# A change to a kernel

A Trainium2 kernel in raw Bass. Each change is traced through the code before it is run; then its result is given, and at the end why.

## The inputs

From the reference program:

~~~python
D_MODEL = 2048
BATCH = 1
SEQ = 256
DEPTH = 1
N_ATTN_HEADS = 8
HEAD_DIM = 128
ATTN_WIDTH = N_ATTN_HEADS * HEAD_DIM
POOL_WIDTH = D_MODEL - ATTN_WIDTH
POOL_WINDOWS = (2, 4, 8, 16)
N_POOL_GROUPS = len(POOL_WINDOWS)
POOL_GROUP_DIM = POOL_WIDTH // N_POOL_GROUPS
MIX_WIDTH = ATTN_WIDTH + POOL_WIDTH
IN_PROJ_WIDTH = 3 * ATTN_WIDTH + POOL_WIDTH
MOBA_BLOCK = 256
MOBA_TOPK = 3
Q_CHUNK = 32
ROT_DIM = HEAD_DIM // 4
ROPE_THETA = 500000.0
D_FF = 5632
EPS = 1e-6
NEG_INF = -1e30
MAX_POS_OFFSET = 1024
kernel_name = "hymba_moba_pool_macaron_layer"
_drawn_inputs = setup_inputs
def setup_inputs(seed: int = 0) -> dict:
    key = jax.random.key(seed)
    ks = jax.random.split(key, 20)
    f32 = jnp.float32
    def normal(k, shape, fan_in):
        return jax.random.normal(k, shape, f32) * (fan_in ** -0.5)
    def gain(k, shape):
        return 1.0 + 0.02 * jax.random.normal(k, shape, f32)
    x = jax.random.normal(ks[0], (BATCH, SEQ, D_MODEL), f32)
    offsets = jax.random.randint(ks[1], (BATCH, 1), 0, MAX_POS_OFFSET, dtype=jnp.int32)
    positions = (jnp.arange(SEQ, dtype=jnp.int32)[None, :] + offsets).astype(jnp.int32)
    return {
        "x": x,
        "positions": positions,
        "norm_ffn1": gain(ks[2], (DEPTH, D_MODEL)),
        "w1_gate": normal(ks[3], (DEPTH, D_MODEL, D_FF), D_MODEL),
        "w1_up": normal(ks[4], (DEPTH, D_MODEL, D_FF), D_MODEL),
        "w1_down": normal(ks[5], (DEPTH, D_FF, D_MODEL), D_FF),
        "norm_mix": gain(ks[6], (DEPTH, D_MODEL)),
        "w_in": normal(ks[7], (DEPTH, D_MODEL, IN_PROJ_WIDTH), D_MODEL),
        "pool_w": normal(ks[8], (DEPTH, N_POOL_GROUPS, POOL_GROUP_DIM, POOL_GROUP_DIM), POOL_GROUP_DIM),
        "pool_scale": 1.0 + 0.1 * jax.random.normal(ks[9], (DEPTH, POOL_WIDTH), f32),
        "w_out": normal(ks[10], (DEPTH, MIX_WIDTH, D_MODEL), MIX_WIDTH),
        "norm_ffn2": gain(ks[11], (DEPTH, D_MODEL)),
        "w2_gate": normal(ks[12], (DEPTH, D_MODEL, D_FF), D_MODEL),
        "w2_up": normal(ks[13], (DEPTH, D_MODEL, D_FF), D_MODEL),
        "w2_down": normal(ks[14], (DEPTH, D_FF, D_MODEL), D_FF),
        "norm_final": gain(ks[15], (D_MODEL,)),
    }
def setup_inputs(seed=0):
    import zlib
    import numpy as np
    out = dict(_drawn_inputs(seed))
    spreads = {}
    factors = {'norm_ffn1': 6.471, 'norm_mix': 5.027, 'norm_ffn2': 8.0, 'norm_final': 2.747}
    for name, (base, spread) in spreads.items():
        noise = np.random.default_rng([zlib.crc32(name.encode()), seed]).standard_normal(out[name].shape)
        drawn = base * np.exp(spread * noise) if base else spread * noise
        out[name] = __import__('jax').numpy.asarray(drawn.astype(out[name].dtype))
    for name, factor in factors.items():
        out[name] = (out[name] * factor).astype(out[name].dtype)
    return out
~~~

## The kernel

This version passes the check below. Parts that the changes do not touch are left out, as marked.

~~~python
from contextlib import ExitStack
import numpy as np
import concourse.bass as bass
from concourse import mybir
F32 = mybir.dt.float32
F32R = mybir.dt.float32r
I32 = mybir.dt.int32
ALU = mybir.AluOpType
ACT = mybir.ActivationFunctionType
AX_X = mybir.AxisListType.X
P = 128
D = 2048
S = 256
FF = 5632
HEADS = 8
HD = 128
AW = HEADS * HD
WINDOWS = (2, 4, 8, 16)
GROUPS = len(WINDOWS)
ROT = HD // 4
THETA = 500000.0
EPS = 1e-6
MASKED = -1e30
SCALE = HD ** -0.5
KT = D // P
FT = FF // P
SB = 4
QCOLS = SB * P
GATE_SBS = FF // QCOLS
PIECE_K = 2
SB_PIECES = KT // PIECE_K
GROUP_COLS = 2 * P
RAW_SLOTS = 4
SPLIT_SLOTS = 4
TURN = 2 * RAW_SLOTS
PIECE = PIECE_K * QCOLS
ROW_BLOCKS = D // QCOLS
BLOCK_PIECES = FT // PIECE_K
ROW_PIECES = ROW_BLOCKS * BLOCK_PIECES
GATE_TURNS = 2 * GATE_SBS * SB_PIECES // TURN
FFN_TURNS = GATE_TURNS + ROW_PIECES // TURN
MID_TURNS = 12
MID_TURN = FFN_TURNS
MID_PIECES = MID_TURNS * TURN
Q0, K0, Q1, K1, V0, V1, U0, U1, W0 = range(0, 72, 8)
V_BANKS = (6, 0)
U_PIECES = 4
U_GROUPS = (3, 2, 1, 0)
U_BANKS = (6, 0, 6, 0)
U_READ_AT = tuple(U0 + U_PIECES * (j + 1) + 3 for j in range(GROUPS))
NEAR_AT = {65: 1, 67: 0}
QK_BANKS = (4, 6, 0, 2)
ROTATE_AT = 12
SPREAD_AT, ROW_AT = 19, 24
W_BANKS = (4, 6, 4, 6)
W0_ORDER = (0, 1, 3, 2)
HEAD_STEP = 3
SCORES_AT, TURN_AT, VALUES_AT = 36, 39, 43
KEYS = ((0, P), (P, 3 * P))
POOL_HI_AT, POOL_LO_AT = 67, 68
GATE_BANK, UP_BANK = 0, 2
DOWN_BANKS = (0, 2, 0, 2)
X1_BANK, X2_BANK = 0, 2
TURN_AFTER, FEED_AT, SQUARE_AT, ADD_AT = 2, 6, 7, 3
TURN_H_AT, TURN_STEPS, ROUND_AT, SILU_AT = 4, 8, 12, 12
BLOCK_FEED_AT = 13
SQ = 32
TAIL_PIECES = 4
SCALED_BY_ACT = (slice(0, QCOLS), slice(QCOLS, 2 * QCOLS))
SCALED_BY_DVE = (slice(2 * QCOLS, 3 * QCOLS), slice(3 * QCOLS, D))
EARLY_MEAN_AT = 10
TWO_PI = 2 * np.pi
PI_A = 6.28125
PI_B = float(np.float32(np.round((TWO_PI - PI_A) * 2.0 ** 20) / 2.0 ** 20))
PI_C = float(np.float32(TWO_PI - PI_A - PI_B))
ROUND_MAGIC = 1.5 * 2.0 ** 23
PI_32 = float(np.nextafter(np.float32(np.pi), np.float32(0)))
def layer_kernel(nc, x, positions, norm_ffn1, w1_gate, w1_up, w1_down, norm_mix, w_in, pool_w,
                 pool_scale, w_out, norm_ffn2, w2_gate, w2_up, w2_down, norm_final,
                 c_ident, c_mask, c_ratio, c_freq, out):
    with ExitStack() as ctx:
        place = [(nc.sbuf_base + 31) // 32 * 32]
        def at(name, shape, dt, offset=None):
            size = 4
            for n in shape[1:]:
                size *= n
            if offset is None:
                offset = place[0]
                place[0] += (size + 31) // 32 * 32
            return nc.alloc_sbuf_tensor_at(name, shape, dt, offset=offset)
# ... lines 91 to 99 left out
        r_row = at("r_row", [P, S], F32)
        ones = at("ones", [P, P], F32)
        ident = at("ident", [P, P], F32)
        gains = at("gains", [P, 3 * KT + 8], F32)
# ... lines 104 to 136 left out
        diag = at("diag", [P, 2, P], F32)
# ... lines 138 to 141 left out
        banks = ctx.enter_context(nc.psum_tensor("banks", [P, 8, 512], F32))
        def sem(name):
            return ctx.enter_context(nc.semaphore(name))
# ... lines 145 to 180 left out
        row_ready = sem("row_ready")
# ... lines 182 to 188 left out
        qk_scaled = sem("qk_scaled")
# ... lines 190 to 195 left out
        pooled_hi_groups = sem("pooled_hi_groups")
        pooled_lo_groups = sem("pooled_lo_groups")
        pool_mixed = sem("pool_mixed")
        pool_mix_hi = sem("pool_mix_hi")
        pool_mix_ready = sem("pool_mix_ready")
# ... lines 201 to 213 left out
        out_stored = sem("out_stored")
        ffns = [
            dict(gate=w1_gate, up=w1_up, down=w1_down, turn=0, sb=0, norm=0, added=0),
            dict(gate=w2_gate, up=w2_up, down=w2_down, turn=FFN_TURNS + MID_TURNS, sb=GATE_SBS,
                 norm=2, added=4 * ROW_BLOCKS),
        ]
        W_ADDED = 2 * ROW_BLOCKS
        def paired(bank):
            return banks[:, bank:bank + 2, :].rearrange("p b (k q) -> p (b k) q", k=2)
        block = ctx.enter_context(nc.Block())
        @block.sync
        def _(sp):
            def load(dst, src, turn, c, wait=True):
                if wait:
                    sp.wait_ge(lo_ready, turn * TURN + 2 * c - 2 * RAW_SLOTS + 2)
                sp.dma_start(dst, src).then_inc(raw_landed[c % RAW_SLOTS], 16)
            def load_wide(w, kc, col, turn, c, wait=True):
                load(raw[:, c % RAW_SLOTS, :].rearrange("p (t n) -> p t n", n=QCOLS),
                     w[kc * 4 * P:(kc + 1) * 4 * P, bass.ds(col, QCOLS)]
                     .rearrange("(t p) n -> p t n", p=P), turn, c, wait)
            def load_group(g, half, c):
                load(raw[:, c % RAW_SLOTS, :].rearrange("p (t n) -> p t n", n=GROUP_COLS),
                     w_in[half * 8 * P:(half + 1) * 8 * P,
                          3 * AW + g * GROUP_COLS:3 * AW + (g + 1) * GROUP_COLS]
                     .rearrange("(t p) n -> p t n", p=P), MID_TURN, c)
            def load_gate_up(f, i):
                turn = f["turn"] + 2 * i
                for c in range(8):
                    load_wide(f["gate"] if c < 4 else f["up"], c % 4, i * QCOLS, turn, c)
            def load_start():
                def x_pair(j):
                    sp.dma_start(xr[:, :, 2 * j * P:2 * (j + 1) * P],
                                 x[:, 2 * j * P:2 * (j + 1) * P]
                                 .rearrange("(t p) n -> p t n", p=P)).then_inc(x_landed[j], 16)
                def half_chunk(p):
                    sp.dma_start(raw[:, p // 2, p % 2 * PIECE:(p % 2 + 1) * PIECE]
                                 .rearrange("p (t n) -> p t n", n=QCOLS),
                                 w1_gate[2 * p * P:2 * (p + 1) * P, 0:QCOLS]
                                 .rearrange("(t p) n -> p t n", p=P))\
                      .then_inc((half_landed, raw_landed)[p % 2][p // 2], 16)
# ... lines 254 to 269 left out
            def load_down(f):
                turn = f["turn"] + GATE_TURNS
                for c in range(ROW_PIECES // 2):
                    if f["turn"] and c == 10:
                        sp.wait_ge(piece_used, turn * TURN)
                        sp.dma_start(out_gain[:, :], norm_final.rearrange("(o d) -> o d", o=1)
                                     .broadcast_to((P, D))).then_inc(out_gain_landed, 16)
                    load_wide(f["down"], c % (FT // 4), c // (FT // 4) * QCOLS, turn, c)
# ... lines 278 to 306 left out
        def _(pe):
            def multiply(turn, p, bank, tiles, width, operand):
                s = p % SPLIT_SLOTS
                pe.wait_ge(lo_ready, turn * TURN + p + 1)
                for b in range(width // P):
# ... lines 312 to 316 left out
                    for j, k in enumerate(tiles):
                        mm = pe.matmul(banks[:, bank + b, 0:S], w_lo[:, s, cols[j]],
                                       operand[:, k, 0:S], start=False, stop=k == KT - 1,
                                       skip_group_check=True)
                mm.then_inc(piece_used, 1)
            def rows_of(t, s, bank, operand, tiles, first, last):
                dst = banks[:, bank + t, :]
                hi, lo = slice(t * P, (t + 1) * P), slice(S + t * P, S + (t + 1) * P)
                for j, k in enumerate(tiles):
                    w = slice(j * QCOLS, (j + 1) * QCOLS)
                    pe.matmul(dst, operand[:, k, hi], w_hi[:, s, w], start=k == first, stop=False)
                    pe.matmul(dst, operand[:, k, lo], w_hi[:, s, w], start=False, stop=False)
                    mm = pe.matmul(dst, operand[:, k, hi], w_lo[:, s, w], start=False,
                                   stop=k == last)
                return mm
            def multiply_rows(turn, p, bank, operand, tiles, first, last):
                pe.wait_ge(lo_ready, turn * TURN + p + 1)
                for t in range(2):
                    mm = rows_of(t, p % SPLIT_SLOTS, bank, operand, tiles, first, last)
                mm.then_inc(piece_used, 1)
            def first_piece():
                for k in range(2):
# ... lines 339 to 345 left out
                    for t in range(2):
# ... lines 347 to 350 left out
                        mm = pe.matmul(dst, act[:, k, hi], w_lo[:, 0, w], start=False, stop=False)
                mm.then_inc(piece_used, 1)
            def turn_pair(pair):
                pe.wait_ge(x_landed[pair], 16)
                if pair >= 4:
                    pe.wait_ge(act_ready, 2 * (pair - 4) + 2)
                for i in range(2):
                    for t in range(2):
                        mm = pe.transpose(banks[:, 4 + pair % 4, i * S + t * P:i * S + (t + 1) * P],
                                          xr[:, t, (2 * pair + i) * P:(2 * pair + i + 1) * P],
                                          ident[:, :])
                mm.then_inc(x_turned, 1)
            def keep_busy(n):
                for _ in range(n):
                    pe.matmul(banks[:, 3, 0:P], ones[:, :], ones[:, :], start=True, stop=True)
            def turn_block(bank, added):
                pe.wait_ge(block_added, added)
                for kk in range(4):
                    for t in range(2):
                        mm = pe.transpose(paired(bank)[:, kk, t * P:(t + 1) * P],
                                          xr[:, t, (12 + kk) * P:(13 + kk) * P],
                                          ident[:, :])
                mm.then_inc(x_turned, 1)
            def gate_up(f, i, first):
                turn, fi = f["turn"] + 2 * i, f["sb"] + i
# ... lines 376 to 399 left out
            def down(f):
                turn, sb = f["turn"] + GATE_TURNS, f["sb"] + GATE_SBS
                for p in range(ROW_PIECES):
# ... lines 403 to 413 left out
                    if f["turn"] == 0 or p < ROW_PIECES - TAIL_PIECES:
                        multiply_rows(turn, p, bank, h, tiles, 0, FT - 1)
                    else:
                        pe.wait_ge(lo_ready, turn * TURN + p + 1)
                        mm = rows_of(0, p % SPLIT_SLOTS, bank, h, tiles, 0, FT - 1)
                if f["turn"]:
                    mm.then_inc(tail_half, 1)
                    for p in range(ROW_PIECES - TAIL_PIECES, ROW_PIECES):
                        n = p % BLOCK_PIECES
                        mm = rows_of(1, p % SPLIT_SLOTS, DOWN_BANKS[3], h, (2 * n, 2 * n + 1), 0,
                                     FT - 1)
                    mm.then_inc(tail_half, 1)
            def head_scores(hd):
                if hd == 0:
                    pe.wait_ge(row_ready, 1)
                pe.wait_ge(qk_ready, 2 if hd < 4 else 4)
                if hd >= 2:
                    pe.wait_ge(scores_masked, hd - 1)
                for t, (a, b) in enumerate(KEYS):
                    mm = pe.matmul(banks[:, 4 + hd % 2, a:b], qk[:, hd, t * P:(t + 1) * P],
                                   qk[:, HEADS + hd, 0:b - a], start=True, stop=True)
                mm.then_inc(scores_ready, 1)
            def head_turn(hd):
                pe.wait_ge(probs_ready, hd + 1)
                if hd == 0:
                    pe.wait_ge(qk_scaled, 4)
                else:
                    pe.wait_ge(probsT_ready, hd)
                for j in range(3):
                    mm = pe.transpose(banks[:, 2, j * P:(j + 1) * P],
                                      probs[:, hd % 2, j * P:(j + 1) * P], ident[:, :])
                mm.then_inc(probs_turned, 1)
            def head_values(hd):
                pe.wait_ge(probsT_ready, hd + 1)
                pe.wait_ge(v_ready, 2 if hd < 4 else 4)
                if hd >= 1:
                    pe.wait_ge(attn_ready, hd)
                d = slice(hd * HD, (hd + 1) * HD)
                pe.matmul(banks[:, 3, 0:S], v[:, 0, d], probsT[:, hd % 2, 0:S],
                          start=True, stop=False, skip_group_check=True)
                pe.matmul(banks[:, 3, P:S], v[:, 1, d], probsT[:, hd % 2, S:S + P],
                          start=False, stop=True, skip_group_check=True).then_inc(values_ready, 1)
            def mix_groups(gs, done):
                pe.wait_ge(done, 2)
                pe.wait_ge(u_read, 4)
                pe.wait_ge(attn_ready, HEADS)
                if gs[0] == 0:
                    pe.wait_ge(pool_mix_ready, 4)
                for g in gs:
                    for db in range(2):
                        for c in range(2):
                            mm = pe.matmul(banks[:, 2 * (g % 2) + db, 0:S],
                                           pool_w_sb[:, g, c, db * P:(db + 1) * P],
                                           u[:, 2 * g + c, :], start=c == 0, stop=c == 1)
                        mm.then_inc(pool_mixed, 1)
            def spread_r():
                pe.wait_ge(diag_ready, 1)
                pe.wait_ge(ones_ready, 1)
                pe.wait_ge(qk_scaled, 1)
                for t in range(2):
                    mm = pe.matmul(banks[:, 4, t * P:(t + 1) * P], ones[:, :], diag[:, t, :],
                                   start=True, stop=True)
                mm.then_inc(row_turned, 1)
            def middle():
                for p in range(MID_PIECES):
                    if p < V0:
                        s, n = p // 8, p % 8
                        if p == Q1:
                            pe.wait_ge(act_ready, 2 * KT)
                        if s == 0:
                            pe.wait_ge(act_ready, KT + PIECE_K * (n + 1))
                        multiply_rows(MID_TURN, p, QK_BANKS[s], act, (2 * n, 2 * n + 1), 0, KT - 1)
                        if p == TURN_AFTER:
                            turn_block(X1_BANK, 8)
                        if p == SPREAD_AT:
                            spread_r()
                    elif p < U0:
                        vb, n = (p - V0) // 8, p % 8
                        if n == 0:
                            pe.wait_ge(qk_scaled, 2 + vb)
                        multiply_rows(MID_TURN, p, V_BANKS[vb], act, (2 * n, 2 * n + 1), 0, KT - 1)
                    elif p < W0:
                        j, n = (p - U0) // U_PIECES, p % U_PIECES
                        if n == 0 and j < 2:
                            pe.wait_ge(v_ready, 2 * j + 2)
                        elif n == 0:
                            pe.wait_ge(u_read, j - 1)
                        multiply(MID_TURN, p, U_BANKS[j], range(4 * n, 4 * n + 4), GROUP_COLS, act)
                    else:
                        nb, n = (p - W0) // 8, p % 8
                        if n == 0:
                            if nb == 0:
                                pe.wait_ge(scores_masked, HEADS)
                            elif nb == 1:
                                pe.wait_ge(u_read, 3)
                            else:
                                pe.wait_ge(block_added, W_ADDED + 2 * (nb - 1))
                        k = 4 * W0_ORDER[n // 2] + PIECE_K * (n % 2)
                        if nb == 0:
                            if k < 8:
                                pe.wait_ge(attn_ready, k + 2)
                            else:
                                pe.wait_ge(pool_mix_ready, (k - 12 if k >= 12 else k - 4) + 2)
                        multiply_rows(MID_TURN, p, W_BANKS[nb], h, (k, k + 1), 0, 11)
                    if (p - SCORES_AT) % HEAD_STEP == 0 and 0 <= (p - SCORES_AT) // HEAD_STEP < HEADS:
                        head_scores((p - SCORES_AT) // HEAD_STEP)
                    if (p - TURN_AT) % HEAD_STEP == 0 and 0 <= (p - TURN_AT) // HEAD_STEP < HEADS:
                        head_turn((p - TURN_AT) // HEAD_STEP)
                    if (p - VALUES_AT) % HEAD_STEP == 0 and 0 <= (p - VALUES_AT) // HEAD_STEP < HEADS:
                        head_values((p - VALUES_AT) // HEAD_STEP)
                    if p == POOL_HI_AT:
                        mix_groups((2, 3), pooled_hi_groups)
                    if p == POOL_LO_AT:
                        mix_groups((0, 1), pooled_lo_groups)
            pe.wait_ge(ones_ready, 1)
            keep_busy(4)
            pe.wait_ge(first_const_landed, 16 * 2)
            pe.transpose(banks[:, 7, 0:KT], first_gain_rows[:, :],
                         ident[0:KT, 0:KT]).then_inc(gains_turned, 1)
            keep_busy(4)
            turn_pair(0)
            keep_busy(4)
            for f in ffns:
                gate_up(f, 0, True)
                with pe.Fori(1, GATE_SBS) as i:
                    gate_up(f, i, False)
# ... lines 540 to 543 left out
        def _(act_e):
            def round_piece(turn, p, n, width, fresh=False):
                s = p % SPLIT_SLOTS
                if fresh and p < SB_PIECES:
                    act_e.wait_ge((half_landed, raw_landed)[p % 2][p // 2], 16)
                elif p % 2 == 0:
                    act_e.wait_ge(raw_landed[(p // 2) % RAW_SLOTS], (turn + p // TURN + 1) * 16)
                if not (fresh and p < SPLIT_SLOTS):
                    act_e.wait_ge(piece_used, turn * TURN + p - SPLIT_SLOTS + 1)
                off = p % 2 * PIECE
                act_e.activation(w_hi[:, s, :], raw[:, (p // 2) % RAW_SLOTS, off:off + PIECE],
                                 ACT.Copy).then_inc(hi_ready, 1)
            def round_first_tile(k):
                act_e.wait_ge((first_tile_landed, half_landed[0])[k], 16)
                act_e.activation(w_hi[:, 0, k * QCOLS:(k + 1) * QCOLS],
                                 raw[:, 0, k * QCOLS:(k + 1) * QCOLS],
                                 ACT.Copy).then_inc((first_tile_hi, hi_ready)[k], 1)
            def feed_tile(norm, k, src):
                act_e.activation(act[:, k, 0:S], src, ACT.Copy,
                                 scale=gains[:, norm * KT + k:norm * KT + k + 1])\
                     .then_inc(act_hi_ready, 1)
            def feed_block(norm, nb):
                act_e.wait_ge(block_turned, 3 * (norm - 1) + nb + 1)
                for kk in range(4):
                    feed_tile(norm, 4 * nb + kk, x_block[:, kk, :])
            def feed_last(norm, bank):
                act_e.wait_ge(x_turned, 8 + norm)
                for kk in range(4):
                    feed_tile(norm, 12 + kk, paired(bank)[:, kk, :])
            def square_block(norm, nb):
                count = 2 * ROW_BLOCKS * norm + 2 * nb
                for t in range(2):
                    if count + t >= 2:
                        act_e.wait_ge(block_squared, count + t - 1)
                    act_e.activation(gu[:, t, :], xr[:, t, nb * QCOLS:(nb + 1) * QCOLS], ACT.Square,
                                     accum_out=block_sums[:, t, nb:nb + 1]).then_inc(block_squared, 1)
            def square_roots(norm):
                act_e.wait_ge(meansq_ready, norm + 1)
                act_e.activation(col_tmp[:, 0, :], r_col[:, :], ACT.Sqrt).then_inc(roots_ready, 1)
            def scale_rows(s):
                act_e.wait_ge(piece_used, MID_TURN * TURN + 8 * (s + 1))
                act_e.wait_ge(r_ready, 2)
                if s == 0:
                    act_e.wait_ge(block_squared, 4 * ROW_BLOCKS)
                else:
                    act_e.wait_ge(qk_ready, s)
                for t in range(2):
                    ins = act_e.activation(gu[:, t, :], banks[:, QK_BANKS[s] + t, :], ACT.Copy,
                                           scale=r_col[:, t:t + 1])
                ins.then_inc(qk_scaled, 1)
            def silu(turn, f, first):
                act_e.wait_ge(piece_used, (turn + 1) * TURN)
                if first:
                    act_e.wait_ge(r_ready, f["norm"] + 1)
                    act_e.wait_ge(block_squared, 2 * ROW_BLOCKS * (f["norm"] + 1))
                for t in range(2):
                    ins = act_e.activation(gu[:, t, :], banks[:, GATE_BANK + t, :], ACT.Silu,
                                           scale=r_col[:, t:t + 1])
                ins.then_inc(silu_ready, 1)
            def round_h(n, k, src):
                act_e.wait_ge(h_turned, n + 1)
                act_e.activation(h[:, bass.ds(k, SB), 0:S],
                                 src[:, :, :], ACT.Copy).then_inc(h_hi_ready, 1)
            def gate_up(f, i, first):
                turn, fi = f["turn"] + 2 * i, f["sb"] + i
# ... lines 609 to 652 left out
            def last_rows(t):
# ... lines 654 to 665 left out
                for cols in SCALED_BY_ACT:
                    act_e.activation(out_rows[:, t, cols], out_rows[:, t, cols], ACT.Copy,
                                     scale=r_col[:, t:t + 1]).then_inc(row_scaled_act, 1)
            def middle():
                for p in range(MID_PIECES):
# ... lines 671 to 695 left out
                    if p in (V1 + 3, U0 + 3):
# ... lines 697 to 699 left out
                        for t in range(2):
                            act_e.activation(v[:, t, vb * QCOLS:(vb + 1) * QCOLS],
                                             banks[:, V_BANKS[vb] + t, :], ACT.Copy,
                                             scale=r_col[:, t:t + 1]).then_inc(v_ready, 1)
                    if p in U_READ_AT:
                        j = U_READ_AT.index(p)
                        g, b = U_GROUPS[j], U_BANKS[j]
                        act_e.wait_ge(piece_used, MID_TURN * TURN + U0 + U_PIECES * (j + 1))
                        act_e.activation(u[:, 2 * g:2 * g + 2, :], banks[:, b:b + 2, S:2 * S],
                                         ACT.Copy).then_inc(half_copied, 1)
                    hd = (p - SCORES_AT - 5) // HEAD_STEP
                    if (p - SCORES_AT - 5) % HEAD_STEP == 0 and 0 <= hd < HEADS:
                        act_e.wait_ge(negmax_ready, hd + 1)
                        for t, (a, b) in enumerate(KEYS):
                            row = probs[:, hd % 2, a:b]
                            act_e.activation(row, row, ACT.Exp, bias=negmax[:, hd % 2, t:t + 1],
                                             accum_out=rowsum[:, hd % 2, t:t + 1])\
                                 .then_inc(exp_ready, 1)
                    hd = (p - TURN_AT - 4) // HEAD_STEP
                    if (p - TURN_AT - 4) % HEAD_STEP == 0 and 0 <= hd < HEADS:
                        act_e.wait_ge(probs_turned, hd + 1)
                        if hd >= 2:
                            act_e.wait_ge(values_ready, hd - 1)
                        act_e.activation(probsT[:, hd % 2, :], banks[:, 2, 0:3 * P],
                                         ACT.Copy).then_inc(probsT_ready, 1)
                    hd = (p - VALUES_AT - 4) // HEAD_STEP
                    if (p - VALUES_AT - 4) % HEAD_STEP == 0 and 0 <= hd < HEADS:
                        act_e.wait_ge(values_ready, hd + 1)
                        act_e.activation(h[:, hd, 0:S], banks[:, 3, 0:S],
                                         ACT.Copy).then_inc(attn_hi_ready, 1)
                    if p in (POOL_HI_AT + 4, POOL_LO_AT + 4):
                        gs = (2, 3) if p == POOL_HI_AT + 4 else (0, 1)
                        for j, g in enumerate(gs):
                            for db in range(2):
                                act_e.wait_ge(pool_mixed, (4 if gs[0] == 0 else 0) + 2 * j + db + 1)
                                act_e.activation(h[:, HEADS + 2 * g + db, 0:S],
                                                 banks[:, 2 * (g % 2) + db, 0:S], ACT.Copy,
                                                 scale=gains[:, 3 * KT + 2 * g + db:3 * KT + 2 * g + db + 1])\
                                     .then_inc(pool_mix_hi, 1)
                    if p >= W0 + 8:
                        nb = (p - W0) // 8
                        if p % 8 == SQUARE_AT:
                            feed_block(2, nb - 1)
                            act_e.wait_ge(block_added, W_ADDED + 2 * nb)
                            square_block(2, nb - 1)
            act_e.dma_start(first_gain_rows[:, :], norm_ffn1.rearrange("l (k p) -> (l k) p", p=P))\
                 .then_inc(first_const_landed, 16)
            for f in ffns:
                gate_up(f, 0, True)
                with act_e.Fori(1, GATE_SBS) as i:
                    gate_up(f, i, False)
# ... lines 751 to 756 left out
        def _(dve):
            def split_piece(turn, p):
                s = p % SPLIT_SLOTS
                dve.wait_ge(hi_ready, turn * TURN + p + 1)
                off = p % 2 * PIECE
                dve.tensor_tensor(w_lo[:, s, :], raw[:, (p // 2) % RAW_SLOTS, off:off + PIECE],
                                  w_hi[:, s, :].bitcast(F32), ALU.subtract).then_inc(lo_ready, 1)
            def split_first_tile(k):
                dve.wait_ge((first_tile_hi, hi_ready)[k], 1)
                w = slice(k * QCOLS, (k + 1) * QCOLS)
                dve.tensor_tensor(w_lo[:, 0, w], raw[:, 0, w], w_hi[:, 0, w].bitcast(F32),
                                  ALU.subtract).then_inc((first_tile_ready, lo_ready)[k], 1)
            def feed_pair(norm, k, srcs):
                dve.wait_ge(act_hi_ready, norm * KT + k + 2)
                for j, src in enumerate(srcs):
                    dve.scalar_tensor_tensor(
                        act[:, k + j, S:2 * S], src, gains[:, norm * KT + k + j:norm * KT + k + j + 1],
                        act[:, k + j, 0:S].bitcast(F32), ALU.mult, ALU.subtract).then_inc(act_ready, 1)
            def feed_block(norm, nb):
                for kk in (0, 2):
                    feed_pair(norm, 4 * nb + kk, [x_block[:, kk + j, :] for j in range(2)])
            def feed_last(norm, bank):
                for kk in (0, 2):
                    feed_pair(norm, 12 + kk, [paired(bank)[:, kk + j, :] for j in range(2)])
            def turn_squares(dst, src, first, count):
                for m in range(first, first + count):
                    i, j = m // SB, m % SB
                    rows, cols = slice(j * SQ, (j + 1) * SQ), slice(i * SQ, (i + 1) * SQ)
                    ins = dve.transpose(
                        dst[cols, :, :].rearrange("p k (t q) -> p k t q", t=2)[:, :, :, rows],
                        src[rows, :, :].rearrange("p t (k q) -> p k t q", k=SB)[:, :, :, cols])
                return ins
            def turn_block(nb, added, step, steps):
                dve.wait_ge(block_added, added)
                ins = turn_squares(x_block, xr[:, :, nb * QCOLS:(nb + 1) * QCOLS],
                                   16 // steps * step, 16 // steps)
                if step == steps - 1:
                    ins.then_inc(block_turned, 1)
            def mean_square(norm):
                dve.wait_ge(block_squared, 2 * ROW_BLOCKS * (norm + 1))
                dve.tensor_reduce(col_tmp[:, 1, :], block_sums[:, :, :], AX_X, ALU.add)\
                   .then_inc(sums_added, 1)
                dve.wait_ge(sums_added, norm + 1)
                dve.tensor_scalar(r_col[:, :], col_tmp[:, 1, :], 1.0 / D, EPS, ALU.mult,
                                  ALU.add).then_inc(meansq_ready, 1)
            newton_steps = [0]
            def step(ins):
                newton_steps[0] += 1
                ins.then_inc(newton_step, 1)
                dve.wait_ge(newton_step, newton_steps[0])
            def inverse_root(n, cols):
                dve.wait_ge(roots_ready, n)
                ms, y, tmp = r_col[:, cols], col_tmp[:, 0, cols], col_tmp[:, 1, cols]
                step(dve.reciprocal(y, y))
                step(dve.tensor_tensor(tmp, y, y, ALU.mult))
                step(dve.scalar_tensor_tensor(tmp, tmp, -0.5, ms, ALU.mult, ALU.mult))
                dve.scalar_tensor_tensor(ms, tmp, 1.5, y, ALU.add, ALU.mult).then_inc(r_ready, 1)
                dve.wait_ge(r_ready, n)
            def across(row, n):
                return row.unsqueeze(1).to_broadcast([row.shape[0], n, S])
            def product(n, turn):
                dve.wait_ge(piece_used, turn * TURN)
                dve.wait_ge(silu_ready, n + 1)
                for t in range(2):
                    ins = dve.scalar_tensor_tensor(gu[:, t, :], banks[:, UP_BANK + t, :],
                                                   r_col[:, t:t + 1], gu[:, t, :], ALU.mult, ALU.mult)
                ins.then_inc(product_ready, 1)
            def turn_h(n, dst, step):
                dve.wait_ge(product_ready, n + 1)
                ins = turn_squares(dst, gu, 2 * step, 2)
                if step == TURN_STEPS - 1:
                    ins.then_inc(h_turned, 1)
            def split_h(n, k, src):
                dve.wait_ge(h_hi_ready, n + 1)
                dve.tensor_tensor(h[:, bass.ds(k, SB), S:2 * S],
                                  src[:, :, :],
                                  h[:, bass.ds(k, SB), 0:S].bitcast(F32),
                                  ALU.subtract).then_inc(h_ready, 1)
            def add_block(nb, bank, weight, used):
                dve.wait_ge(piece_used, used)
                for t in range(2):
                    row = xr[:, t, nb * QCOLS:(nb + 1) * QCOLS]
                    dve.scalar_tensor_tensor(row, banks[:, bank + t, :], weight, row,
                                             ALU.mult, ALU.add).then_inc(block_added, 1)
# ... lines 841 to 890 left out
            def begin_mean():
                dve.wait_ge(block_squared, 2 * ROW_BLOCKS * 3 + 2 * ROW_BLOCKS - 2)
                dve.tensor_reduce(col_tmp[:, 1, :], block_sums[:, :, 0:ROW_BLOCKS - 1], AX_X,
                                  ALU.add).then_inc(sums_added, 1)
                dve.wait_ge(sums_added, 4)
                dve.tensor_scalar(early_mean[:, :], col_tmp[:, 1, :], 1.0 / D, EPS, ALU.mult,
                                  ALU.add).then_inc(mean_begun, 1)
            def gain_block(nb):
                dve.wait_ge(out_gain_landed, 16)
                dve.wait_ge(block_added, ffns[1]["added"] + 2 * nb + 2)
                cols = slice(nb * QCOLS, (nb + 1) * QCOLS)
                for t in range(2):
                    dve.tensor_tensor(out_rows[:, t, cols], xr[:, t, cols], out_gain[:, cols],
                                      ALU.mult).then_inc(block_gained, 1)
# ... lines 905 to 926 left out
                def step(ins):
                    n[0] += 1
                    ins.then_inc(trig_step, 1)
                    dve.wait_ge(trig_step, n[0])
# ... lines 931 to 944 left out
            def rotate(s):
                dve.wait_ge(qk_scaled, s + 1)
                if s == 0:
                    dve.wait_ge(trig_ready, 1)
# ... lines 949 to 960 left out
            def turn_qk(s, step):
                dve.wait_ge(rope_step, 4 * s + 4)
                k = QK_TILES[s]
                first = 3 * step
                ins = turn_squares(qk[:, k:k + SB, :], gu, first, min(3, 16 - first))
                if first + 3 >= 16:
                    ins.then_inc(qk_ready, 1)
            near_steps = [0]
            def near_window(g):
                def step(ins):
                    near_steps[0] += 1
                    ins.then_inc(window_step, 1)
                    dve.wait_ge(window_step, near_steps[0])
                dve.wait_ge(u_ready, U_GROUPS.index(g) + 1)
                dve.wait_ge(pooled_hi_groups, 2)
                own = u[:, 2 * g:2 * g + 2, :]
                cur = own
# ... lines 978 to 987 left out
                dve.scalar_tensor_tensor(own, cur, 1.0 / WINDOWS[g], own, ALU.mult,
                                         ALU.subtract).then_inc(pooled_lo_groups, 1)
            def middle():
                for p in range(MID_PIECES):
# ... lines 992 to 999 left out
                    if p == 11:
# ... lines 1001 to 1005 left out
                        for t in range(2):
                            ins = dve.tensor_scalar(diag[:, t, :], ident[:, :], r_col[:, t:t + 1], None,
                                                    ALU.mult)
                        ins.then_inc(diag_ready, 1)
                    if ROTATE_AT <= p < ROTATE_AT + 32:
                        blk, step = (p - ROTATE_AT) // 8, (p - ROTATE_AT) % 8
                        if step == 0:
                            rotate(blk)
                        elif step < 7:
                            turn_qk(blk, step - 1)
                    if p == ROW_AT:
                        dve.wait_ge(row_turned, 1)
                        dve.tensor_copy(r_row[:, :], banks[:, 4, 0:S]).then_inc(row_ready, 1)
                    if p in U_READ_AT:
                        j = U_READ_AT.index(p)
                        g, b = U_GROUPS[j], U_BANKS[j]
                        us = u[:, 2 * g:2 * g + 2, :]
                        dve.wait_ge(half_copied, 1 + j)
                        dve.tensor_tensor(us, banks[:, b:b + 2, 0:S], us, ALU.add)\
                           .then_inc(u_read, 1)
                        dve.wait_ge(u_read, 1 + j)
                        dve.wait_ge(row_ready, 1)
                        dve.tensor_tensor(us, us, across(r_row[:, :], 2),
                                          ALU.mult).then_inc(u_ready, 1)
                    if p in NEAR_AT:
                        near_window(NEAR_AT[p])
                    hd = (p - SCORES_AT - 4) // HEAD_STEP
                    if (p - SCORES_AT - 4) % HEAD_STEP == 0 and 0 <= hd < HEADS:
                        if hd >= 2:
# ... lines 1035 to 1046 left out
                    if (p - SCORES_AT - 5) % HEAD_STEP == 0 and 0 <= hd < HEADS:
# ... lines 1048 to 1050 left out
                        dve.wait_ge(rowinv_ready, hd + 1)
                        for t, (a, b) in enumerate(KEYS):
                            row = probs[:, hd % 2, a:b]
                            ins = dve.tensor_scalar(row, row, rowinv[:, hd % 2, t:t + 1], None,
                                                    ALU.mult)
                        ins.then_inc(probs_ready, 1)
                    hd = (p - VALUES_AT - 5) // HEAD_STEP
                    if (p - VALUES_AT - 5) % HEAD_STEP == 0 and 0 <= hd < HEADS:
                        dve.wait_ge(attn_hi_ready, hd + 1)
                        dve.tensor_tensor(h[:, hd, S:2 * S], banks[:, 3, 0:S],
                                          h[:, hd, 0:S].bitcast(F32),
                                          ALU.subtract).then_inc(attn_ready, 1)
                    if p in (POOL_HI_AT + 4, POOL_LO_AT + 4):
                        gs = (2, 3) if p == POOL_HI_AT + 4 else (0, 1)
                        for j, g in enumerate(gs):
                            for db in range(2):
                                k = HEADS + 2 * g + db
                                dve.wait_ge(pool_mix_hi, (4 if gs[0] == 0 else 0) + 2 * j + db + 1)
                                dve.scalar_tensor_tensor(
                                    h[:, k, S:2 * S], banks[:, 2 * (g % 2) + db, 0:S],
                                    gains[:, 3 * KT + 2 * g + db:3 * KT + 2 * g + db + 1],
                                    h[:, k, 0:S].bitcast(F32), ALU.mult,
                                    ALU.subtract).then_inc(pool_mix_ready, 1)
                    if p >= W0 + 8:
                        nb = (p - W0) // 8
                        if p % 8 == ADD_AT:
                            add_block(nb - 1, W_BANKS[nb - 1], 1.0, MID_TURN * TURN + W0 + 8 * nb)
                        if 0 <= p % 8 - ADD_AT < 4:
                            turn_block(nb - 1, W_ADDED + 2 * nb, p % 8 - ADD_AT, 4)
                        if p % 8 == SQUARE_AT:
                            feed_block(2, nb - 1)
            dve.memset(ones[:, :], 1.0).then_inc(ones_ready, 1)
            dve.wait_ge(gains_turned, 1)
            dve.tensor_copy(gains[:, 0:KT], banks[:, 7, 0:KT]).then_inc(gains_ready, 1)
            for f in ffns:
                gate_up(f, 0, True)
                with dve.Fori(1, GATE_SBS) as i:
                    gate_up(f, i, False)
# ... lines 1089 to 1094 left out
        def _(pool):
            def far_windows():
                n = [0]
                def step(ins):
                    n[0] += 1
                    ins.then_inc(pool_step, 1)
                    pool.wait_ge(pool_step, n[0])
                for g in (3, 2):
                    pool.wait_ge(u_ready, U_GROUPS.index(g) + 1)
                    own = u[:, 2 * g:2 * g + 2, :]
                    cur = own
                    for j in range(g + 1):
                        d = 2 ** j
                        nxt = window[:, j % 2, :, :]
                        pool.tensor_copy(nxt[:, :, 0:d], cur[:, :, 0:d])
                        step(pool.tensor_tensor(nxt[:, :, d:S], cur[:, :, d:S], cur[:, :, 0:S - d],
                                                ALU.add))
                        cur = nxt
                    step(pool.tensor_tensor(cur[:, :, 0:16], cur[:, :, 0:16],
                                            ratio[:, g, :].unsqueeze(1).to_broadcast([P, 2, 16]),
                                            ALU.mult))
                    step(pool.tensor_scalar(cur, cur, 1.0 / WINDOWS[g], None, ALU.mult))
                    pool.tensor_tensor(own, cur, own, ALU.subtract).then_inc(pooled_hi_groups, 1)
            pool.wait_ge(qk_ready, 4)
            far_windows()
TRIG_STEPS = 11
QK_TILES = (0, HEADS, SB, HEADS + SB)
_INS = ["x", "positions", "norm_ffn1", "w1_gate", "w1_up", "w1_down", "norm_mix", "w_in", "pool_w",
        "pool_scale", "w_out", "norm_ffn2", "w2_gate", "w2_up", "w2_down", "norm_final"]
_DROP_LEAD = {"x", "w1_gate", "w1_up", "w1_down", "w_in", "pool_w", "w_out", "w2_gate", "w2_up",
# ... lines 1125 to 1140 left out
def build(nc, args):
    layer_kernel(nc, **args)
def kernel(**inputs):
# ... lines 1144 to 1150 left out
    for name, a in named.items():
        arrays[f"in_{name}"] = a
        ap = nc.dram_tensor(f"in_{name}", a.shape, _mybir.dt.from_np(a.dtype),
                            kind="ExternalInput").ap()
        args[name] = ap[0] if name in _DROP_LEAD else ap
    o = nc.dram_tensor("out_0", (1, S, D), _mybir.dt.float32, kind="ExternalOutput").ap()
# ... lines 1157 to 1161 left out
~~~

## The check

Each version is built for the chip and then run in the instruction-level simulator with its race detector on. The run must end, and the outputs must be finite and agree with the reference within bounds. A version can fail by a data race, a semaphore race, a deadlock, NaN or inf, wrong values, a read of memory that it has not written, or a refusal by the build. The simulator fills memory that was never written with NaN and refuses most reads of bytes that still belong to an earlier tile.

## Change 1, to the kernel above

~~~diff
--- before.py
+++ after.py
@@ -51,13 +51,14 @@
 NEAR_AT = {65: 1, 67: 0}
 QK_BANKS = (4, 6, 0, 2)
 ROTATE_AT = 12
-SPREAD_AT, ROW_AT = 19, 24
+ROW_AT = 40
 W_BANKS = (4, 6, 4, 6)
 W0_ORDER = (0, 1, 3, 2)
 HEAD_STEP = 3
-SCORES_AT, TURN_AT, VALUES_AT = 36, 39, 43
+SCORES_AT, TURN_AT, VALUES_AT = 36, 39, 42
 KEYS = ((0, P), (P, 3 * P))
-POOL_HI_AT, POOL_LO_AT = 67, 68
+MIX_AT, MIXED_AT = 67, 71
+MIX_GROUPS = (2, 3, 0, 1)
 GATE_BANK, UP_BANK = 0, 2
 DOWN_BANKS = (0, 2, 0, 2)
 X1_BANK, X2_BANK = 0, 2
@@ -220,6 +221,8 @@
         W_ADDED = 2 * ROW_BLOCKS
         def paired(bank):
             return banks[:, bank:bank + 2, :].rearrange("p b (k q) -> p (b k) q", k=2)
+        def mixed_sums(g, db):
+            return banks[:, g, db * S:(db + 1) * S]
         block = ctx.enter_context(nc.Block())
         @block.sync
         def _(sp):
@@ -424,8 +427,6 @@
                                      FT - 1)
                     mm.then_inc(tail_half, 1)
             def head_scores(hd):
-                if hd == 0:
-                    pe.wait_ge(row_ready, 1)
                 pe.wait_ge(qk_ready, 2 if hd < 4 else 4)
                 if hd >= 2:
                     pe.wait_ge(scores_masked, hd - 1)
@@ -448,30 +449,31 @@
                 pe.wait_ge(v_ready, 2 if hd < 4 else 4)
                 if hd >= 1:
                     pe.wait_ge(attn_ready, hd)
+                else:
+                    pe.wait_ge(row_ready, 1)
                 d = slice(hd * HD, (hd + 1) * HD)
                 pe.matmul(banks[:, 3, 0:S], v[:, 0, d], probsT[:, hd % 2, 0:S],
                           start=True, stop=False, skip_group_check=True)
                 pe.matmul(banks[:, 3, P:S], v[:, 1, d], probsT[:, hd % 2, S:S + P],
                           start=False, stop=True, skip_group_check=True).then_inc(values_ready, 1)
-            def mix_groups(gs, done):
-                pe.wait_ge(done, 2)
+            def mix_groups():
                 pe.wait_ge(u_read, 4)
                 pe.wait_ge(attn_ready, HEADS)
-                if gs[0] == 0:
-                    pe.wait_ge(pool_mix_ready, 4)
-                for g in gs:
+                for g in MIX_GROUPS:
+                    pe.wait_ge(pooled_hi_groups if g >= 2 else pooled_lo_groups, 2)
                     for db in range(2):
                         for c in range(2):
-                            mm = pe.matmul(banks[:, 2 * (g % 2) + db, 0:S],
+                            mm = pe.matmul(mixed_sums(g, db),
                                            pool_w_sb[:, g, c, db * P:(db + 1) * P],
-                                           u[:, 2 * g + c, :], start=c == 0, stop=c == 1)
+                                           u[:, 2 * g + c, :], start=c == 0, stop=c == 1,
+                                           skip_group_check=True)
                         mm.then_inc(pool_mixed, 1)
             def spread_r():
                 pe.wait_ge(diag_ready, 1)
                 pe.wait_ge(ones_ready, 1)
-                pe.wait_ge(qk_scaled, 1)
+                pe.wait_ge(qk_scaled, 4)
                 for t in range(2):
-                    mm = pe.matmul(banks[:, 4, t * P:(t + 1) * P], ones[:, :], diag[:, t, :],
+                    mm = pe.matmul(banks[:, 3, t * P:(t + 1) * P], ones[:, :], diag[:, t, :],
                                    start=True, stop=True)
                 mm.then_inc(row_turned, 1)
             def middle():
@@ -485,8 +487,6 @@
                         multiply_rows(MID_TURN, p, QK_BANKS[s], act, (2 * n, 2 * n + 1), 0, KT - 1)
                         if p == TURN_AFTER:
                             turn_block(X1_BANK, 8)
-                        if p == SPREAD_AT:
-                            spread_r()
                     elif p < U0:
                         vb, n = (p - V0) // 8, p % 8
                         if n == 0:
@@ -515,16 +515,16 @@
                             else:
                                 pe.wait_ge(pool_mix_ready, (k - 12 if k >= 12 else k - 4) + 2)
                         multiply_rows(MID_TURN, p, W_BANKS[nb], h, (k, k + 1), 0, 11)
+                    if (p - VALUES_AT) % HEAD_STEP == 0 and 0 <= (p - VALUES_AT) // HEAD_STEP < HEADS:
+                        head_values((p - VALUES_AT) // HEAD_STEP)
+                    if (p - TURN_AT) % HEAD_STEP == 0 and 0 <= (p - TURN_AT) // HEAD_STEP < HEADS:
+                        head_turn((p - TURN_AT) // HEAD_STEP)
+                    if p == SCORES_AT:
+                        spread_r()
                     if (p - SCORES_AT) % HEAD_STEP == 0 and 0 <= (p - SCORES_AT) // HEAD_STEP < HEADS:
                         head_scores((p - SCORES_AT) // HEAD_STEP)
-                    if (p - TURN_AT) % HEAD_STEP == 0 and 0 <= (p - TURN_AT) // HEAD_STEP < HEADS:
-                        head_turn((p - TURN_AT) // HEAD_STEP)
-                    if (p - VALUES_AT) % HEAD_STEP == 0 and 0 <= (p - VALUES_AT) // HEAD_STEP < HEADS:
-                        head_values((p - VALUES_AT) // HEAD_STEP)
-                    if p == POOL_HI_AT:
-                        mix_groups((2, 3), pooled_hi_groups)
-                    if p == POOL_LO_AT:
-                        mix_groups((0, 1), pooled_lo_groups)
+                    if p == MIX_AT:
+                        mix_groups()
             pe.wait_ge(ones_ready, 1)
             keep_busy(4)
             pe.wait_ge(first_const_landed, 16 * 2)
@@ -727,14 +727,13 @@
                         act_e.wait_ge(values_ready, hd + 1)
                         act_e.activation(h[:, hd, 0:S], banks[:, 3, 0:S],
                                          ACT.Copy).then_inc(attn_hi_ready, 1)
-                    if p in (POOL_HI_AT + 4, POOL_LO_AT + 4):
-                        gs = (2, 3) if p == POOL_HI_AT + 4 else (0, 1)
-                        for j, g in enumerate(gs):
+                    if p == MIXED_AT:
+                        for j, g in enumerate(MIX_GROUPS):
                             for db in range(2):
-                                act_e.wait_ge(pool_mixed, (4 if gs[0] == 0 else 0) + 2 * j + db + 1)
-                                act_e.activation(h[:, HEADS + 2 * g + db, 0:S],
-                                                 banks[:, 2 * (g % 2) + db, 0:S], ACT.Copy,
-                                                 scale=gains[:, 3 * KT + 2 * g + db:3 * KT + 2 * g + db + 1])\
+                                k = 2 * g + db
+                                act_e.wait_ge(pool_mixed, 2 * j + db + 1)
+                                act_e.activation(h[:, HEADS + k, 0:S], mixed_sums(g, db), ACT.Copy,
+                                                 scale=gains[:, 3 * KT + k:3 * KT + k + 1])\
                                      .then_inc(pool_mix_hi, 1)
                     if p >= W0 + 8:
                         nb = (p - W0) // 8
@@ -1015,7 +1014,7 @@
                             turn_qk(blk, step - 1)
                     if p == ROW_AT:
                         dve.wait_ge(row_turned, 1)
-                        dve.tensor_copy(r_row[:, :], banks[:, 4, 0:S]).then_inc(row_ready, 1)
+                        dve.tensor_copy(r_row[:, :], banks[:, 3, 0:S]).then_inc(row_ready, 1)
                     if p in U_READ_AT:
                         j = U_READ_AT.index(p)
                         g, b = U_GROUPS[j], U_BANKS[j]
@@ -1060,16 +1059,15 @@
                         dve.tensor_tensor(h[:, hd, S:2 * S], banks[:, 3, 0:S],
                                           h[:, hd, 0:S].bitcast(F32),
                                           ALU.subtract).then_inc(attn_ready, 1)
-                    if p in (POOL_HI_AT + 4, POOL_LO_AT + 4):
-                        gs = (2, 3) if p == POOL_HI_AT + 4 else (0, 1)
-                        for j, g in enumerate(gs):
+                    if p == MIXED_AT:
+                        for j, g in enumerate(MIX_GROUPS):
                             for db in range(2):
-                                k = HEADS + 2 * g + db
-                                dve.wait_ge(pool_mix_hi, (4 if gs[0] == 0 else 0) + 2 * j + db + 1)
+                                k = 2 * g + db
+                                dve.wait_ge(pool_mix_hi, 2 * j + db + 1)
                                 dve.scalar_tensor_tensor(
-                                    h[:, k, S:2 * S], banks[:, 2 * (g % 2) + db, 0:S],
-                                    gains[:, 3 * KT + 2 * g + db:3 * KT + 2 * g + db + 1],
-                                    h[:, k, 0:S].bitcast(F32), ALU.mult,
+                                    h[:, HEADS + k, S:2 * S], mixed_sums(g, db),
+                                    gains[:, 3 * KT + k:3 * KT + k + 1],
+                                    h[:, HEADS + k, 0:S].bitcast(F32), ALU.mult,
                                     ALU.subtract).then_inc(pool_mix_ready, 1)
                     if p >= W0 + 8:
                         nb = (p - W0) // 8
~~~

### Trace

1. The hunks, in order.
 - Constants: `ROW_AT` 24 to 40, `SPREAD_AT` dropped, `VALUES_AT` 43 to 42, one `MIX_AT, MIXED_AT = 67, 71`, and `MIX_GROUPS`.
 - `mixed_sums(g, db)`: bank g, columns `db * S:(db + 1) * S`, so two results share a bank.
 - `head_scores`: loses the `row_ready` wait. `head_values(0)` gains it.
 - `mix_groups`: one call, group waits inside the loop, no `pool_mix_ready` wait, `skip_group_check`.
 - `spread_r`: bank 4 to bank 3, `qk_scaled` 1 to 4, called at p = 36.
 - PE order at one p: values, turn, spread, scores, mix.
 - ACT and DVE: one block at p = 71 over four groups. The DVE row copy reads bank 3.

2. Is bank 3 free for `spread_r`? Block s = 3 uses `QK_BANKS[3]` = 2, so banks 2 and 3. `scale_rows` increments `qk_scaled` on its last read, and `pe.wait_ge(qk_scaled, 4)` covers that read. DVE copies bank 3 after `row_turned`, and `head_values(0)` waits `row_ready` before writing bank 3. `head_turn` uses bank 2. Both waits are engine-attached completions, so the region is ordered.

3. Does `head_scores(0)` still need `row_ready`? It protected bank 4 from scores while DVE copied the row. The row is no longer in bank 4, and `qk_ready` 2 follows the scaling of s = 0, which read banks 4 and 5. First use of `r_row` is DVE p = 55, behind `row_ready`.

4. Can the moved spread hang PE at p = 36? `piece_used` in this phase is then 37, so ACT may round through piece 40 (`piece_used` >= p - 3). The call site of `scale_rows(3)` is left out. Its printed waits are 32 pieces, `r_ready` 2 and `qk_ready` 3, the last of which DVE's `turn_qk(2, ...)` finishes at step p = 34. Nothing printed makes those need PE past 36.

5. Can head h at p = 42 + 3h hang?
 - `probsT_ready` h+1 comes from ACT at 43 + 3h, whose round needs 40 + 3h pieces, and PE has used 43 + 3h.
 - `attn_ready` h comes from DVE at 44 + 3h (ACT part at 43 + 3h), needing 41 + 3h pieces.
 - First, h = 0: `v_ready` 2 comes at ACT p = 43, needing 40 pieces; `row_ready` at DVE 40. Satisfied.
 - Middle, h = 4, p = 54: DVE 56 passes the U read at 55, whose ACT half needs 52 pieces; 55 are used.
 - Last, h = 7, p = 63: DVE 65 runs `near_window(1)`, which needs `pooled_hi_groups` 2 and `u_ready` 3. Pool needs only `qk_ready` and `u_ready`. ACT 63 needs 60 pieces, and 64 are used.
 The reordered `head_turn(h+1)` needs DVE 44 + 3h, which needs scores h+1, issued at p = 39 + 3h. No cycle follows. Parts of the mask and probability code are left out.

6. Do the mix and the W pieces agree? At p = 67 PE needs `attn_ready` 8 (k = 6), from DVE 68, needing 65 pieces, with 67 used. The mix follows. At p = 68, k = 12 waits `pool_mix_ready` 2; ACT 71 needs 68 pieces, exactly what is used. Order (2, 3, 0, 1) gives counts 2, 4, 6, 8 for k = 12, 14, 8, 10, matching `(k - 12 if k >= 12 else k - 4) + 2`. The counts close.

7. Are banks 0 to 3 free before the mix? `u_read` 4 follows the last reads of banks 0 and 1. `probsT_ready` 8 was awaited by `head_values(7)`, freeing bank 2. `attn_ready` 8 frees bank 3.

8. Does `start=True` for db = 1 spoil db = 0 in the same bank? The Trainium skill's PSUM page says the flag clears bits over the bank, not data. The db = 0 pair is finished by then and nothing accumulates there later, so values stand.

9. Are the accesses inside one bank ordered between engines? PE increments `pool_mixed` after each db. For g = 2:
 - PE writes bank 2 columns 0:256, `pool_mixed` = 1, then writes bank 2 columns 256:512, `pool_mixed` = 2.
 - ACT waits `pool_mixed` >= `2 * j + db + 1` = 1, then reads bank 2 columns 0:256.
 So ACT's read may run while PE writes the same bank. For g = 0 (j = 2) the wait is 5 and PE then writes db = 1 of bank 0. For the last, g = 1 (j = 3), it is 7, with PE's eighth result still to write in bank 1.

10. Could another wait cover it? ACT at p = 71 rounds with `piece_used` >= 68 pieces. Piece 67 increments in `multiply_rows`, before `mix_groups` is issued, so this says nothing of the mix. Piece 68 lies after the mix, but it waits for `pool_mix_ready` 2, which itself comes after ACT's first reads. ACT therefore cannot have waited for piece 68 before its first read. Nothing orders the first pair.

11. A second pair: after ACT reads (g, 0), `pool_mix_hi` rises to 2j+1 and DVE reads (g, 0). ACT goes on to (g, 1) behind `pool_mixed` only. Both engines read bank g over all 128 partitions at once; no wait separates them. The two reads are directly adjacent in issue, so overlap is the normal case.

12. Do disjoint columns save it? The PSUM page states that collisions are by bank and 32-partition quadrant, reads against reads included, and disjoint columns of a bank still collide. All operands span 128 partitions. Before the change each db had its own bank, and the `pool_mix_ready` 4 wait kept groups 0 and 1 off banks in use. Likewise `feed_pair` waits for `k + 2` so that both ACT reads of a bank end before DVE reads it. The changed code drops that discipline.

13. Operand legality: `mixed_sums` is 256 fp32 columns inside one 2 KiB bank, ACT and DVE may read PSUM, and `scalar_tensor_tensor` has one PSUM tensor. `gains` columns 3 * KT + k are the same as before. No new SBUF is allocated.

14. Weighing: the moves of spread, values and scores close on their waits, and no hang or wrong count appears. What stays open is bank g at the mix, with PE writing one half while ACT or DVE reads the other, or DVE reading one half while ACT reads the other. The forecast is a PSUM bank conflict, reported as a race. The remaining doubt is whether the detector charges the pair by bank rather than by bytes.

Verdict before the run: it fails with a data race (chance of passing: 25 in 100).

### Result

The version failed with a data race.

~~~text
PsumBankConflict: PSUM bank conflict (core 0): Activation READ(banks) and the earlier PE WRITE(banks) both use PSUM bank 2, partitions 0-31, and nothing orders them: the earlier instruction is PE instruction #4164 and engine Activation is only synchronized with PE instructions through #4162.
Prior Instruction I-3348 :  PE Matmult out=[dt.float32@banks_set+1280:[[4096, 128], [1, 256]]] in=[dt.float32@u_71_set+1280:[[2048, 128], [1, 256]], dt.float32@pool_w_sb_74_set+1408:[[2048, 128], [1, 128]]] start_tensor_calc=False stop_tensor_calc=True tile_size=(128, 128) tile_position=(0, 0)  update:S[pool_mixed]++1
Current Instruction I-6149 : ACT Activation wait:S[pool_mixed]>=1 out=[dt.float32r@h_51_set+6144:[[22528, 128], [1, 256]]] in=[dt.float32@banks_set+1024:[[4096, 128], [1, 256]], 0, dt.float32@gains_59_set+52:[[56, 128], [1, 1]], 0] func=ActivationFunctionType.Copy  update:S[pool_mix_hi]++1
~~~

## Trying a fix

Step 9 found it, and step 11 its second pair: ACT's read at +1024 (bank 2, db = 0) waits `pool_mixed` >= 1, which covers PE #4162, while #4164 writes +1280 (db = 1). Both waits must count the whole group, since the shared banks are intended.

~~~diff
--- before.py
+++ after.py
@@ -732,5 +732,5 @@
                             for db in range(2):
                                 k = 2 * g + db
-                                act_e.wait_ge(pool_mixed, 2 * j + db + 1)
+                                act_e.wait_ge(pool_mixed, 2 * j + 2)
                                 act_e.activation(h[:, HEADS + k, 0:S], mixed_sums(g, db), ACT.Copy,
                                                  scale=gains[:, 3 * KT + k:3 * KT + k + 1])\
@@ -1064,5 +1064,5 @@
                             for db in range(2):
                                 k = 2 * g + db
-                                dve.wait_ge(pool_mix_hi, 2 * j + db + 1)
+                                dve.wait_ge(pool_mix_hi, 2 * j + 2)
                                 dve.scalar_tensor_tensor(
                                     h[:, HEADS + k, S:2 * S], mixed_sums(g, db),
~~~

ACT reads bank g only after both PE results, and DVE reads it only after both ACT reads. PE then writes other banks. The highest counts are 8 and 8, exactly what is issued, and PE's wait for `pool_mix_ready` 2 comes after the whole mix, so no cycle arises. The remaining risk is a hidden fault around the moved `spread_r` or the left-out lines; the printed waits close, so a pass is likely. Chance of passing: 91 in 100.

The patched version passed the check.

The run confirms that the two raised waits clear the reported conflict, in the simulator only, since the patched version was not run on a chip. The patch cures the fault and keeps the shared banks. It gives up ACT's early read of db = 0 beside PE's db = 1, and DVE's beside ACT's. "Both waits must count the whole group" is too strong: PE could instead wait between halves. No run tested the DVE hunk alone.

## Why change 1 failed

The rule is on the Trainium skill's PSUM page: two engines may not use one PSUM bank in the same 32-partition quadrant at once, whatever the columns, reads against reads included. The passing kernel wrote `banks[:, 2 * (g % 2) + db, 0:S]`, a bank per result, with a `pool_mix_ready` wait of 4 before banks were reused. A chip would be harmed too if the accesses overlapped: the page gives an error status and wrong data (chip not run).

The trace in hindsight. Step 9 decided it, step 10 showed that no piece wait covers the pair, and step 12 supplied the rule. The result settles step 14's doubt: the check charges by bank, not bytes. Step 11's second pair, ACT on (g, 1) beside DVE on (g, 0), was not reported; the patched version orders it by the raised `pool_mix_hi` wait. Step 11's "overlap is the normal case" is a guess. Steps 4 and 5 lean on left-out lines, and the patched version, which keeps that order, ends its run in the simulator.

To carry over. When a change packs two results into the same quadrants of one PSUM bank, check that the producer's signal for the first half also covers its write of the second, or that the second write waits for the readers of the first half. Check too that two reading engines are ordered there, because disjoint columns do not separate engines within a bank and quadrant.
